# A change to a kernel

A Trainium2 kernel in raw Bass. Each change is traced through the code before it is run; then its result is given, and at the end why.

## The inputs

From the reference program:

~~~python
D_MODEL = 1024
BATCH = 1
SEQ = 512
DEPTH = 2
CTX_LEN = 256
GRID_W = 64
BLOCK = 128
WINDOW = 128
ROPE_BASE = 10000.0
EPS = 1e-6
N_MOD = 6
D_FF = 4 * D_MODEL
A_HEADS = 4
A_HEAD_DIM = D_MODEL // 8
A_WIDTH = A_HEADS * A_HEAD_DIM
A_GATES = 4 * A_HEADS
B_HEADS = 8
B_KV_HEADS = 2
B_HEAD_DIM = D_MODEL // 16
B_WIDTH = B_HEADS * B_HEAD_DIM
B_KV_WIDTH = B_KV_HEADS * B_HEAD_DIM
AB_IN = 4 * A_WIDTH + A_GATES + B_WIDTH + 2 * B_KV_WIDTH
AB_OUT = A_WIDTH + B_WIDTH
C_HEADS = 8
C_KV_HEADS = 2
C_HEAD_DIM = D_MODEL // 8
C_WIDTH = C_HEADS * C_HEAD_DIM
C_KV_WIDTH = C_KV_HEADS * C_HEAD_DIM
C_IN = C_WIDTH + 2 * C_KV_WIDTH
D_MIX = D_MODEL
HEAD_DIM = 64
A_WIDTH_2 = A_HEADS * HEAD_DIM
A_CHUNK = 128
B_DK = 64
B_DV = 64
B_WIDTH_2 = B_HEADS * B_DV
B_CONV = 4
B_CHUNK = 64
C_HEADS_2 = 4
C_DK = 32
C_DV = 64
C_KEY = C_HEADS_2 * C_DK
C_WIDTH_2 = C_HEADS_2 * C_DV
C_RANK = 16
C_TAU = 16.0
C_CHUNK = 64
D_FF_2 = 2816
ALPHA = (2.0 * DEPTH) ** 0.25
EPS_2 = 1e-5
def setup_inputs(seed=0):
    out = dict(first_inputs(seed))
    for name, value in second_inputs(seed + 1).items():
        if name != "x":
            out[name + "_2"] = value
    return out
def setup_inputs(seed=0):
    import zlib
    import numpy as np
    out = dict(_drawn_inputs(seed))
    spreads = {}
    factors = {'norm1_g': 3.129,
     'mlstm_norm_g': 8.0,
     'swa_q_norm_g': 8.0,
     'swa_k_norm_g': 8.0,
     'swa_sink': 8.0,
     'c_q_norm_g': 8.0,
     'c_k_norm_g': 8.0,
     'sgu_ln_g_2': 8.0,
     'sgu_ln_b_2': 57.543,
     'sgu_b_2': 3.502,
     'gdn_norm_g_2': 2.838,
     'gla_gate_b_2': 8.0,
     'gla_norm_g_2': 5.131}
    for name, (base, spread) in spreads.items():
        noise = np.random.default_rng([zlib.crc32(name.encode()), seed]).standard_normal(out[name].shape)
        drawn = base * np.exp(spread * noise) if base else spread * noise
        out[name] = __import__('jax').numpy.asarray(drawn.astype(out[name].dtype))
    for name, factor in factors.items():
        out[name] = (out[name] * factor).astype(out[name].dtype)
    return out
~~~

## The kernel

This version passes the check below. Parts that the changes do not touch are left out, as marked.

~~~python
from contextlib import ExitStack
import numpy as np
import concourse.bass as bass
from concourse import mybir
F32 = mybir.dt.float32
F32R = mybir.dt.float32r
ALU = mybir.AluOpType
ACT = mybir.ActivationFunctionType
AX = mybir.AxisListType.X
P = 128
D = 1024
KD = D // P
CTX = 256
SEQ = 512
TOK = CTX + SEQ
# ... lines 16 to 21 left out
ALPHA = 4.0 ** 0.25
NEG = -1e30
ALL = [(0, 384), (384, 768)]
LAT = [(256, 768)]
# ... lines 26 to 45 left out
    at, out = 0, {}
# ... lines 47 to 86 left out
def ftiles(w, cols, kt=KD):
# ... lines 88 to 102 left out
def ttiles(w, cols, kt=KD):
# ... lines 104 to 130 left out
class Signal:
    def __init__(self, sem):
        self.sem = sem
        self.seen = {}
    def at(self, who, k):
        return self.seen.get(who, 0) + k + 1
    def advance(self, who, n):
        self.seen[who] = self.seen.get(who, 0) + n
    def next(self, who, step=1):
        self.seen[who] = self.seen.get(who, 0) + step
        return self.seen[who]
class Out:
    def __init__(self, bank, ready, who, freed, reuse):
        self.bank, self.ready, self.who, self.freed, self.reuse = bank, ready, who, freed, reuse
class Banks:
    def __init__(self):
        self.n, self.done, self.user = 0, {"act": 0, "dve": 0}, [None] * 8
        self.first = 0
    def take(self, who):
        bank = self.first + self.n % (8 - self.first)
        self.n += 1
        self.done[who] += 1
        out = Out(bank, self.n, who, self.done[who], self.user[bank])
        self.user[bank] = (who, self.done[who])
        return out
def program(nc, xT_d, vec_d, shared_d, first_d, second_d, gup_d, sguw_d, sgub_d, crow_d, ada_d, w_d, out_d):
    with ExitStack() as ctx:
        def sb(name, cols):
            return ctx.enter_context(nc.sbuf_tensor(name, [P, cols], F32))
        def signal(name):
            return Signal(ctx.enter_context(nc.semaphore(name)))
# ... lines 162 to 165 left out
        XH = ctx.enter_context(nc.sbuf_tensor("XH", [P, 2 * KD, TOK], F32))
        X, H = XH[:, 0:KD, :], XH[:, KD:2 * KD, :]
        H_r = nc.alloc_sbuf_tensor_at("H_r", [P, KD, TOK], F32R, offset=nc.sbuf_base - KD * TOK * 4)
# ... lines 169 to 175 left out
        mods = ctx.enter_context(nc.sbuf_tensor("mods", [P, 2, 2, 48], F32))
        amul = ctx.enter_context(nc.sbuf_tensor("amul", [P, 2, 2, 2, 8], F32))
        cs = ctx.enter_context(nc.sbuf_tensor("cs", [P, 8, 2], F32))
        small = sb("small", 160)
        PS = ctx.enter_context(nc.psum_tensor("PS", [P, 8, 512], F32))
        def V(name, i=0, n=1):
            return vec[:, VOFF[name][0] + i:VOFF[name][0] + i + n]
        def C(name, i=0, n=P):
            if name in SHARED_AT:
                return con[:, SHARED_AT[name] + i:SHARED_AT[name] + i + n]
            at = FIRST_AT[name] if name in FIRST_AT else SECOND_AT[name]
            return con2[:, at + i:at + i + n]
        def area(at, *dims, of=arena):
            n = int(np.prod(dims))
            assert at + n <= ARENA, (at, n)
            a = of[:, at:at + n]
            if len(dims) == 2:
                return a.rearrange("p (a b) -> p a b", a=dims[0])
            if len(dims) == 3:
                return a.rearrange("p (a b c) -> p a b c", a=dims[0], b=dims[1])
            return a
# ... lines 197 to 206 left out
        evac = {"act": signal("evacuated_by_act"), "dve": signal("evacuated_by_dve")}
# ... lines 208 to 212 left out
        ada_done = signal("ada_products_ready")
        sq_ready = signal("squares_ready")
        sum_ready = signal("sums_ready")
        std_ready = signal("std_ready")
        norm_ready = signal("normed_ready")
        mean_used = signal("mean_used")
        affine_done = signal("norm_scaled")
# ... lines 220 to 226 stand in the diff
        def v_link(dve, ins):
            ins.then_inc(dve_step.sem, 1)
            dve.wait_ge(dve_step.sem, dve_step.next("dve"))
        def end_stage(eng, who):
            eng.drain().then_inc(stage.sem, 1)
            eng.wait_ge(stage.sem, stage.next(who, 3))
        class Weights:
# ... lines 234 to 255 left out
            at = RAW_SLABS
            order = []
            inputs = 0
        def split_up_to(dve, slab):
            while Splits.at < min(slab, N_SLABS):
                n = Splits.at
                dve.wait_ge(slab_loaded[n % RING].sem, 16 * (n // RING + 1))
# ... lines 263 to 295 stand in the diff
                    if o.reuse:
# ... lines 297 to 302 stand in the diff
                        w_hi, w_lo, last_of_slab = split_tiles(pe, t["n"])
                        for o, (lo, hi) in zip(t["outs"], t["segs"]):
                            x_hi, x_lo = t["rhs"](k, lo, hi)
                            for j, (w, x) in enumerate(((w_hi, x_hi), (w_hi, x_lo), (w_lo, x_hi))):
                                flags = dict(start=(k == 0 and j == 0), stop=(k == kt - 1 and j == 2))
                                if t["mode"] == "F":
                                    ins = pe.matmul(PS[:, o.bank, 0:hi - lo], w[:, 0, :], x, **flags)
                                else:
                                    ins = pe.matmul(PS[:, o.bank, 0:t["n"] * P], x, w.rearrange("p a b -> p (a b)"), **flags)
                            if k == kt - 1:
                                ins.then_inc(mm_done.sem, 1)
                        if last_of_slab:
                            if k == kt - 1:
# ... lines 316 to 324 stand in the diff
                t["last_slab"] = tiles[n - 1]["last_slab"]
            return tiles
        ada_loaded = [signal(f"ada_half_loaded{i}") for i in range(ADA_SLOTS)]
        ada_used = signal("ada_half_used")
        def ada_slot(n):
            return (rstd, mean, ada_extra)[n % ADA_SLOTS]
        def ada_fetch(act, n):
# ... lines 332 to 338 left out
        def ada_half(dve, n):
# ... lines 340 to 342 left out
            def summed(s, out):
                at = ada_col(l, m, s) + half
                return nc.vector.scalar_tensor_tensor(out=out, in0=w, scalar=1.0, in1=silu_rows[s][:, 512 * half:512 * half + 512],
                                                      op0=ALU.mult, op1=ALU.mult, accum_out=small[:, at:at + 1])
            if l == 0 or m < ADA_FIRST:
                v_link(dve, summed(1, scratch[:]))
            summed(0, w).then_inc(ada_used.sem, 1)
        def ada_close(dve, l, lo, hi):
            dve.wait_ge(ada_used.sem, 2 * ADA_LATER.index((l, hi - 1)) + 2)
            step = ada_col(l, lo + 1, 0) - ada_col(l, lo, 0)
            for s in range(step // 2):
                at, out = ada_col(l, lo, s), mods[:, l, s, lo:hi]
                parts = [small[:, at + f:at + f + step * (hi - lo - 1) + 1:step] for f in range(2)]
                v_link(dve, nc.vector.tensor_tensor(out, parts[0], parts[1], ALU.add))
                v_link(dve, nc.vector.tensor_tensor(out, out, V("ada_b", 48 * l + lo, hi - lo), ALU.add))
# ... lines 358 to 361 left out
        def gain(l, s, n):
            g = V("norm1_g" if n == 0 else "norm2_g", 8 * l, 8)
            return nc.vector.scalar_tensor_tensor(out=amul[:, l, s, n, :], in0=mods[:, l, s, 24 * n + 8:24 * n + 16],
                                                  scalar=1.0, in1=g, op0=ALU.add, op1=ALU.mult)
        def ada_over(tiles, halves, per):
            for i, n in enumerate(halves):
                tiles[i // per].setdefault("ada_load", []).append(n)
                tiles[i // per + 1].setdefault("ada_sum", []).append(n)
            return -(-len(halves) // per) + 1
        def gemm_evac(eng, who, tiles):
            for i, t in enumerate(tiles + [dict(late=None), dict(late=None)]):
                if who == "act" and i >= 2 and tiles[i - 2]["late"]:
                    tiles[i - 2]["late"](eng)
                if i >= len(tiles):
                    continue
# ... lines 377 to 383 stand in the diff
                    for n in t.get("ada_sum", []):
# ... lines 385 to 390 stand in the diff
                        width = hi - lo if t["mode"] == "F" else t["n"] * P
# ... lines 392 to 397 stand in the diff
        def planned(n):
            Planned.at += n
            return (Planned.at - 1) // SLAB
        def ftile(rhs, segs, who, ev, kt=KD, post=None, late=None):
            return dict(mode="F", n=1, kt=kt, segs=segs, rhs=rhs, ev=ev, post=post, late=late, outs=[banks.take(who) for _ in segs],
                        last_slab=planned(kt))
        def ttile(rhs, toks, n, who, ev):
            return dict(mode="T", n=n, kt=KD, segs=[(P * t, P * t + P) for t in toks], rhs=rhs, ev=ev, post=None, late=None,
                        outs=[banks.take(who) for _ in toks], last_slab=planned(KD * n))
        XHI = area(18464, KD, TOK, of=arena_r)
        XHI2 = area(20480, KD, SEQ, of=arena_r)
# ... lines 409 to 417 left out
        def split_tiles_of(src, second, segs):
            Fresh.need = []
            for k in range(KD):
# ... lines 421 to 423 left out
        def split_dve(src, second, segs):
            def fn(dve):
                for k in range(KD):
# ... lines 427 to 431 left out
        def copy_act(dst, scale=1.0):
            def ev(eng, ps, lo, hi):
                return nc.scalar.activation(dst(lo, hi), ps, ACT.Copy, scale=scale)
            return ev
        def func_act(dst, func):
            def ev(eng, ps, lo, hi):
                return nc.scalar.activation(dst(lo, hi), ps, func)
            return ev
        def copy_dve(dst):
            def ev(eng, ps, lo, hi):
                return nc.vector.tensor_copy(dst(lo, hi), ps)
            return ev
        def streams(lo, hi):
            return [(s, max(lo, a), min(hi, b)) for s, a, b in ((1, 0, CTX), (0, CTX, TOK)) if max(lo, a) < min(hi, b)]
        scratch = sb("scratch", 512)
        diags = scratch
        rstd = sb("rstd", 512)
        mean = sb("mean", 512)
        ada_extra = sb("ada_extra", 512)
        silu_ctx = sb("silu_ctx", D)
        silu_rows = (con2[:, FIRST_AT["cos128"]:FIRST_AT["cos128"] + D], silu_ctx[:])
        def root(i):
            return mean if i == 1 else rstd
# ... lines 455 to 460 stand in the diff
                nc.scalar.activation(r, r, ACT.Exp, scale=-0.5).then_inc(std_ready.sem, 1)
# ... lines 462 to 471 stand in the diff
            a_link(act, ins)
            for i in range(len(segs)):
                power(i)
            for k in range(KD):
                for lo, hi in segs:
                    act.wait_ge(norm_ready.sem, norm_ready.next("act"))
                    affine(act, k, lo, hi).then_inc(affine_done.sem, 1)
        def norm_pe(pe, segs):
            for i, (lo, hi) in enumerate(segs):
                for k in range(KD):
                    pe.wait_ge(sq_ready.sem, sq_ready.next("pe"))
# ... lines 483 to 493 stand in the diff
                high_part(xhi(centred, k, lo, hi), (X if centred else H)[:, k, lo:hi]).then_inc(xhi_ready.sem, 1)
                Splits.order.append(("input", Splits.inputs))
                Splits.inputs += 1
# ... lines 497 to 502 stand in the diff
                    high(parts[n - 2][0], *segs[parts[n - 2][1]])
            for k, i in parts[-2:]:
                high(k, *segs[i])
        tmp_sq = area(0, KD, TOK)
        def modulate(l, n):
            def affine(act, k, lo, hi):
                for s, a, b in streams(lo, hi):
                    ins = nc.scalar.activation(H[:, k, a:b], H[:, k, a:b], ACT.Identity,
                                               bias=mods[:, l, s, 24 * n + k:24 * n + k + 1], scale=amul[:, l, s, n, k:k + 1])
                return ins
            return affine
        def layer_norm_affine(name, l):
            def affine(act, k, lo, hi):
                return nc.scalar.activation(X[:, k, lo:hi], H[:, k, lo:hi], ACT.Identity, bias=V(name + "_b", 8 * l + k),
                                            scale=V(name + "_g", 8 * l + k))
# ... lines 518 to 521 left out
        def ada_act(act):
            act.dma_start(con[:], shared_d).then_inc(loaded.sem, 16)
            act.dma_start(con2[:, 0:FIRST_AT["cos128"]], first_d[:, 0:FIRST_AT["cos128"]]).then_inc(loaded.sem, 16)
            act.dma_start(X[:], xT_d.rearrange("(k p) t -> p k t", p=P)).then_inc(loaded.sem, 16)
# ... lines 526 to 528 left out
            nc.scalar.activation(cs[:, :, 0], V("c", 0, 8), ACT.Silu)
            nc.scalar.activation(cs[:, :, 1], V("c_ctx", 0, 8), ACT.Silu).then_inc(silu_c.sem, 1)
# ... lines 531 to 536 left out
        def ada_pe(pe):
            pe.wait_ge(silu_c.sem, 1)
            for i in range(N_ADA):
                for k in range(KD):
                    w, last_of_slab = raw_tiles(pe, 4)
                    ins = pe.matmul(PS[0:2, 2 + i, :], cs[:, k, :], w.rearrange("p a b -> p (a b)"), start=(k == 0), stop=(k == KD - 1))
                    if last_of_slab:
                        if k == KD - 1:
# ... lines 545 to 550 left out
            for m in range(ADA_FIRST):
                ins = pe.transpose(PS[:, 0, 2 * m:2 * m + 2], ada_rows[0:2, P * m:P * m + P], C("ident")[0:2, 0:2])
            ins.then_inc(ada_done.sem, 1)
        def ada_dve(dve):
# ... lines 555 to 557 left out
            for s in range(2):
                v_link(dve, nc.vector.tensor_tensor(mods[:, 0, s, 0:ADA_FIRST],
                                                    PS[:, 0, 0:2 * ADA_FIRST].rearrange("p (m s) -> p m s", s=2)[:, :, s],
                                                    V("ada_b", 0, ADA_FIRST), ALU.add))
# ... lines 562 to 565 left out
        def head_norm(items, at):
# ... lines 567 to 571 left out
            def act_fn(act):
                for g in range(0, len(items), per):
                    group = range(g, min(g + per, len(items)))
                    for i in group:
                        if i >= HSQ:
                            act.wait_ge(hn_sum.sem, hn_sum.at("act", i - HSQ))
                        nc.scalar.activation(sq[i % HSQ][:, 0:width(items[i])], items[i][0], ACT.Square).then_inc(hn_sq.sem, 1)
# ... lines 579 to 590 left out
            def pe_fn(pe):
                for i, it in enumerate(items):
# ... lines 593 to 595 left out
                    pe.matmul(PS[:, i % 8, 0:width(it)], C(it[2]), sq[i % HSQ][:, 0:width(it)], start=True, stop=True).then_inc(hn_sum.sem, 1)
# ... lines 597 to 610 left out
        def rope(tiles, d, at):
            def pe_fn(pe):
                for i, t in enumerate(tiles):
                    if i >= 4:
                        pe.wait_ge(rope_used.sem, rope_used.at("pe", i - 4))
                    pe.matmul(PS[:, i % 4, :], C(f"rot{d}"), t, start=True, stop=True).then_inc(rope_rot.sem, 1)
# ... lines 617 to 631 left out
        def attention(groups, scale, p_at, pt_at, by_diagonal):
# ... lines 633 to 683 left out
            def dve_fn(dve):
                for i in range(n + 1):
# ... lines 686 to 700 left out
                    if i >= 1:
# ... lines 702 to 707 left out
                        if by_diagonal:
                            if u >= 3:
                                dve.wait_ge(at_t.sem, at_t.at("dve", u - 3))
                            nc.vector.tensor_scalar(diag(u), C("ident"), col(u, 5), None, ALU.mult).then_inc(at_n.sem, 1)
# ... lines 712 to 717 left out
            def act_fn(act):
                for i in range(n + 4):
# ... lines 720 to 728 left out
                    if 2 <= i < n + 2:
# ... lines 730 to 735 left out
                        kt = len(key_tiles(g))
                        src = PS[:, 4:6, :].rearrange("p a b -> p (a b)")[:, 0:kt * P].rearrange("p (a b) -> p a b", a=kt)
                        nc.scalar.activation(turned[gi % 2][:, 0:kt, j * P:j * P + P], src, ACT.Copy).then_inc(at_tc.sem, 1)
# ... lines 739 to 773 left out
        def out_plan(l, segs):
            banks.first = 2
            tiles = with_sums([ftile(x_h, segs, "dve", residual(l, 16, m)) for m in range(KD)], "squares")
            banks.first = 0
            return together(tiles, 2 if len(segs) == 2 else 4)
        def split_hidden(h_hi, h, h_lo):
            def post(dve, o, lo, hi):
                dve.wait_ge(evac[o.who].sem, o.freed)
                v_link(dve, high_part(h_hi(lo, hi), h(lo, hi)))
                nc.vector.tensor_tensor(h_lo(lo, hi), h(lo, hi), h_hi(lo, hi).bitcast(F32), ALU.subtract).then_inc(hidden_ready.sem, 1)
# ... lines 784 to 794 left out
        def mlp_plans(l, segs):
# ... lines 796 to 798 left out
            h_hi, h, h_lo = area(0, n, w, of=arena_r), area(n * w, n, w), area(n * w, n, w, of=arena_r)
# ... lines 800 to 807 left out
            for q in range(PARTS[l]):
# ... lines 809 to 811 left out
                down = ([ftile(lambda k, lo, hi: (h_hi[:, k, lo - off:hi - off], h_lo[:, k, lo - off:hi - off]), segs, "dve",
                               residual(l, 40, m), kt=n) for m in range(KD)])
                out += down_tiles(with_sums(down, "squares") if l == 0 and q == PARTS[l] - 1 else down, len(segs), n)
# ... lines 815 to 829 left out
        def gates_act(act):
# ... lines 831 to 834 left out
            nc.scalar.activation(T1, T1, ACT.Ln, bias=V("one")[0:64]).then_inc(gate_act.sem, 1)
# ... lines 836 to 839 left out
        def gates_dve(dve):
# ... lines 841 to 851 left out
            nc.vector.tensor_tensor(g_, g_, F_, ALU.subtract).then_inc(gate_rows.sem, 1)
# ... lines 853 to 882 left out
        def mlstm_pe(pe):
# ... lines 884 to 900 left out
            for n, (i, s) in enumerate(STEPS):
# ... lines 902 to 909 left out
                for d in range(2):
                    a, b, _ = reach(d, s, lo, hi)
                    for u in range(a // P, b // P):
                        first = 0 if d == 0 or lo else u
# ... lines 914 to 917 left out
        def mlstm_act(act):
            def squares(i):
# ... lines 920 to 923 left out
            for n, (i, s) in enumerate(STEPS):
# ... lines 925 to 929 left out
                for d in range(2):
                    a, b, q = reach(d, s, lo, hi)
                    bias = gt[:, s, d, h:h + 1]
# ... lines 933 to 941 left out
        def mlstm_dve(dve):
# ... lines 943 to 951 left out
            def divide(i):
# ... lines 953 to 955 left out
                sums = PS[:, 4:8, :].rearrange("p (d b) (u c) -> p d b u c", d=2, u=2)
# ... lines 957 to 1013 left out
        def dup_pe(pe):
            for n in range(2):
                for j, (a, b) in enumerate(ALL):
                    ins = pe.matmul(PS[:, 2 * n + j, 0:b - a], C(f"dup{n}"), kb[:, a:b], start=True, stop=True)
            ins.then_inc(dup_ready.sem, 1)
        def dup_act(act):
            act.wait_ge(dup_ready.sem, 1)
            for n in range(2):
                for j, (a, b) in enumerate(ALL):
                    nc.scalar.activation(kd[:, n, a:b], PS[:, 2 * n + j, 0:b - a], ACT.Copy)
        def b_groups():
            out = []
            for blk in range(NT):
# ... lines 1027 to 1032 left out
                for kv in range(2):
                    heads = [4 * kv + j for j in range(4)]
                    half = [64 * (h % 2) for h in heads]
                    def put(ps, kv=kv, blk=blk):
                        for par in range(2):
                            ins = nc.scalar.activation(H[64 * par:64 * par + 64, 4 + 2 * kv:6 + 2 * kv, blk * P:blk * P + P],
                                                       ps[:, par::2, :], ACT.Copy)
                        return ins
                    out.append(dict(q=[qb[o:o + 64, h // 2, blk * P:blk * P + P] for h, o in zip(heads, half)],
                                    k=[kd[o:o + 64, kv, :] for o in half], v=lambda kt, kv=kv: vb[:, kt, 64 * kv:64 * kv + 64],
                                    lat=lat, masks=masks, sinks=[V("sink", h) for h in heads], put=put, m=64))
# ... lines 1044 to 1046 left out
        kc = area(4096, 2, TOK)
        vc = area(5632, 6, 256)
        def c_plan():
            t = [ftile(x_h, LAT, "act", copy_act(to_lat(qc[:, m, :]))) for m in range(8)]
            t += [ftile(x_h, ALL, "dve", copy_dve(to(kc[:, m, :]))) for m in range(2)]
# ... lines 1052 to 1055 left out
        qk_norm_c = head_norm([(qc[:, m, :], qc[:, m, :], "ones", 1.0 / P, "eps1", V("c_q"), None) for m in range(8)]
                              + [(kc[:, m, a:b], kc[:, m, a:b], "ones", 1.0 / P, "eps1", V("c_k"), None) for m in range(2) for a, b in ALL], 18432)
        rope_c = rope([qc[:, m, :] for m in range(8)] + [kc[:, m, CTX:TOK] for m in range(2)], 128, 18432)
        def c_groups():
            out = []
            for blk in range(NLT):
                for kv in range(2):
                    def put(ps, kv=kv, blk=blk):
                        return nc.scalar.activation(H[:, 4 * kv:4 * kv + 4, CTX + blk * P:CTX + blk * P + P], ps, ACT.Copy)
                    out.append(dict(q=[qc[:, 4 * kv + j, blk * P:blk * P + P] for j in range(4)], k=[kc[:, kv, :]] * 4,
                                    v=lambda kt, kv=kv: vc[:, kt, P * kv:P * kv + P], lat=(CTX, TOK), masks=[], sinks=None, put=put, m=P))
# ... lines 1067 to 1078 left out
        XL = X[:, :, CTX:TOK]
        Y = H[:, :, CTX:TOK]
        def ffn_plans(l):
            n = FF2 // P // PARTS[2]
            h_hi, h, h_lo = area(0, n, SEQ, of=arena_r), area(n * SEQ, n, SEQ), area(n * SEQ, n, SEQ, of=arena_r)
            out = []
            banks.first = 2
            for q in range(PARTS[2]):
                up = []
                for m in range(n):
# ... lines 1089 to 1105 stand in the diff
            return out
        cv, cv_done = signal("convolved"), signal("silu_of_conv_done")
        def conv_dve(l, t):
            y, x = area(SC + 2048 + 512 * (t % 4), 512), qkv[:, t, :]
            tap = [V("conv", 48 * l + 12 * i + t) for i in range(4)]
            def post(dve, o, lo, hi):
                dve.wait_ge(evac[o.who].sem, o.freed)
# ... lines 1113 to 1127 left out
        def in_plan(l):
# ... lines 1129 to 1131 left out
            for i, d in enumerate(dsts):
                if i < 4:
                    t.append(ftile(x_x, LAT, "act", func_act(to_lat(d), ACT.Gelu_apprx_tanh)))
                elif i < 16:
                    t.append(ftile(x_x, LAT, "act", copy_act(to_lat(d)), post=conv_dve(l, i - 4), late=conv_act(i - 4)))
                elif i < 20 or i in (24, 25):
                    t.append(ftile(x_x, LAT, "act", func_act(to_lat(d), ACT.Silu)))
                else:
                    t.append(ftile(x_x, LAT, "dve", copy_dve(to_lat(d))))
            t.append(ttile(x_x, range(NCT, NT), 2, "act", copy_act(lambda lo, hi: vg[:, lo // P - NCT, :])))
            return together(t, 4)
# ... lines 1143 to 1150 stand in the diff
            banks.first = 0
            return together(tiles, 4)
        sg_mean, sg_sq, sg_std, sg_v, sg_t, sg_tc, sg_z, sg_w = (signal(n) for n in (
            "sgu_centred", "sgu_squares", "sgu_std", "sgu_v_normed", "sgu_v_turned", "sgu_v_token_major", "sgu_mixed", "sgu_w_masked"))
        wsT = area(SC, 4, P)
        bs_row = area(SC + 512, 512)
        gup = area(SC + 1024, P)
        vt = area(SC + 1536, 4, 256)
        sq2 = area(SC + 2560, 2, 512)
        def sgu_act(act):
            act.wait_ge(sg_mean.sem, sg_mean.next("act"))
            for t in range(2):
                ins = nc.scalar.activation(sq2[:, t, :], vp_[:, t, :], ACT.Square)
            ins.then_inc(sg_sq.sem, 1)
            act.wait_ge(sg_t.sem, sg_t.next("act"))
            a_link(act, nc.scalar.activation(rstd[:], PS[:, 1, :], ACT.Ln, bias=V("eps2"), scale=1.0 / 256))
            nc.scalar.activation(rstd[:], rstd[:], ACT.Exp, scale=-0.5).then_inc(sg_std.sem, 1)
# ... lines 1168 to 1170 left out
        def sgu_pe(pe):
            for t in range(2):
                ins = pe.matmul(PS[:, 0, :], C("ones"), vp_[:, t, :], start=(t == 0), stop=(t == 1))
            ins.then_inc(sg_z.sem, 1)
            pe.wait_ge(sg_sq.sem, sg_sq.next("pe"))
            for t in range(2):
                ins = pe.matmul(PS[:, 1, :], C("ones"), sq2[:, t, :], start=(t == 0), stop=(t == 1))
            ins.then_inc(sg_t.sem, 1)
            pe.wait_ge(sg_v.sem, sg_v.next("pe"))
            for n in range(NLT):
                for t in range(2):
                    ins = pe.transpose(PS[:, 2 + n // 2, 256 * (n % 2) + P * t:256 * (n % 2) + P * t + P],
                                       vp_[:, t, P * n:P * n + P], C("ident"))
# ... lines 1184 to 1186 left out
            for h in range(4):
                o = 64 * (h % 2)
                for n in range(NLT):
                    dst = PS[o:o + 64, 4 + h // 2, P * n:P * n + P]
                    pe.matmul(dst, vt[:, n, 64 * h:64 * h + 64], wsT[:, h, :], start=True, stop=False)
                    ins = pe.matmul(dst, C("ones")[0:1, 0:64], bs_row[0:1, P * h:P * h + P], start=False, stop=True)
            ins.then_inc(sg_z.sem, 1)
        def sgu_dve(dve, l):
            dve.wait_ge(small_loaded.sem, 64 + 48 * l)
            nc.vector.tensor_tensor(wsT, wsT, C("m_ge").unsqueeze(1).to_broadcast([P, 4, P]), ALU.mult).then_inc(sg_w.sem, 1)
            dve.wait_ge(sg_z.sem, sg_z.next("dve"))
            v_link(dve, nc.vector.tensor_scalar(mean[:], PS[:, 0, :], 1.0 / 256, None, ALU.mult))
            for t in range(2):
                ins = nc.vector.tensor_tensor(vp_[:, t, :], vp_[:, t, :], mean[:], ALU.subtract)
# ... lines 1201 to 1203 left out
            for t in range(2):
                v_link(dve, nc.vector.tensor_tensor(vp_[:, t, :], vp_[:, t, :], rstd[:], ALU.mult))
                ins = nc.vector.tensor_scalar(vp_[:, t, :], vp_[:, t, :], V("sgu_g", 2 * l + t), V("sgu_b", 2 * l + t), ALU.mult, ALU.add)
# ... lines 1207 to 1215 left out
        gtg = small[:, 48:56]
# ... lines 1217 to 1222 left out
        def gla_act(act, l):
            act.wait_ge(ga_low.sem, ga_low.next("act"))
            a_link(act, nc.scalar.activation(bc, PS[:, 0, :], ACT.Identity, bias=V("gla_gb", l)))
            a_link(act, nc.scalar.activation(qd_, bc, ACT.Abs))
            a_link(act, nc.scalar.activation(qd_, qd_, ACT.Exp, scale=-1.0))
            nc.scalar.activation(qd_, qd_, ACT.Ln, bias=V("one")).then_inc(ga_log.sem, 1)
# ... lines 1229 to 1235 left out
        def gla_dve(dve, l):
# ... lines 1237 to 1241 left out
            nc.vector.tensor_tensor(kdec.rearrange("p (c t) -> p c t", t=64), b3[:, :, 63:64].to_broadcast([P, 8, 64]), b3,
                                    ALU.subtract).then_inc(ga_cum.sem, 1)
# ... lines 1244 to 1253 left out
            for h in range(4):
                dve.wait_ge(ga_s.sem, ga_s.next("dve"))
                nc.vector.tensor_tensor(pTg[:, :, P * h:P * h + P], PS[:, GS[h], :].rearrange("p (n t) -> p n t", n=4),
                                        C("m_gla").unsqueeze(1).to_broadcast([P, 4, P]), ALU.mult).then_inc(ga_pt.sem, 1)
# ... lines 1258 to 1296 left out
        def rows_act(act, l):
# ... lines 1298 to 1303 left out
            nc.scalar.activation(small[0:8, 56:57], V("a_log", l)[0:8], ACT.Exp).then_inc(gr_exp.sem, 1)
# ... lines 1305 to 1310 left out
        def rows_dve(dve, l):
# ... lines 1312 to 1319 left out
            nc.vector.tensor_tensor(s1.rearrange("p (c t) -> p c t", t=P), r3[:, :, P - 1:P].to_broadcast([8, 4, P]), r3,
                                    ALU.subtract).then_inc(gr_rows.sem, 1)
# ... lines 1322 to 1378 left out
        def solve_pe(pe):
            for p in range(4):
                if p >= 1:
                    pe.wait_ge(so_kb.sem, so_kb.at("pe", p - 1))
                pe.matmul(PS[:, 0, :], C("selp", P * p)[0:8], R4[0:8, :], start=True, stop=True).then_inc(so_beta.sem, 1)
# ... lines 1384 to 1499 left out
        S = area(11264, 4, P)
# ... lines 1501 to 1508 left out
        def rec_pe(pe):
# ... lines 1510 to 1516 left out
            for p in range(4):
                if p >= 2:
                    pe.wait_ge(re_qd.sem, re_qd.next("pe"))
                pe.matmul(PS[:, 1 + p % 2, :], C("selp", P * p)[0:8], egx[0:8, :], start=True, stop=True).then_inc(re_eg.sem, 1)
# ... lines 1521 to 1545 left out
            re_gtx.advance("pe", 1)
        def rec_act(act):
# ... lines 1548 to 1555 left out
            re_o.advance("act", 4)
        def rec_dve(dve):
# ... lines 1558 to 1562 left out
            for n in range(4):
                if n >= 1:
                    dve.wait_ge(re_w.sem, re_w.next("dve"))
                    nc.vector.tensor_tensor(rr, vtok[:, n, :], PS[:, 0, :], ALU.subtract).then_inc(re_r.sem, 1)
                if n < 3:
                    dve.wait_ge(re_s.sem, re_s.next("dve"))
                    blocks_of = C("blk64").unsqueeze(1).to_broadcast([P, 4, P])
# ... lines 1570 to 1579 left out
        gdn_norm = [head_norm([(Y[:, 2 + p, :], Y[:, 2 + p, :], "blk64", 1.0 / 64, "eps2", V("gdn_g", l), zp[:, p, :]) for p in range(4)], SC)
# ... lines 1581 to 1589 left out
                act.dma_start(gup[0:16, :], gup_d[l]).then_inc(small_loaded.sem, 16)
            return fn
        stages = []
        def add(pe=None, act=None, dve=None, barrier=True):
            stages.append((pe, act, dve, barrier))
        def add_gemm(tiles, before=None):
            tiles[0]["input_ready"] = (xlo_ready, Fresh.need)
            def act_fn(e):
# ... lines 1598 to 1604 stand in the diff
                if before:
                    before(e)
                norm_dve(e, segs, centred)
            add(None if summed else lambda e: norm_pe(e, segs),
                lambda e: norm_act(e, segs, eps, centred, affine, summed), dve_fn, barrier=last)
            split_tiles_of(X if centred else H, centred, segs)
        def add_split(src, second, segs):
            add(None, None, split_dve(src, second, segs), barrier=False)
            split_tiles_of(src, second, segs)
        add(ada_pe, ada_act, ada_dve)
        add_norm(ALL, "eps1", False, modulate(0, 0), summed=False, before=lambda e: split_up_to(e, RAW_SLABS + 3))
# ... lines 1616 to 1623 left out
        add_split(H, False, ALL)
# ... lines 1625 to 1628 left out
        add_gemm(c_plan(), before=rope_act)
# ... lines 1630 to 1632 left out
        add_split(H, False, LAT)
        add_gemm(out_plan(1, LAT))
        add_norm(LAT, "eps1", False, modulate(1, 1))
        add_gemm(mlp_plans(1, LAT))
        add_split(X, True, LAT)
        for l in range(2):
            add_gemm(ffn_plans(l), before=second_loads(l))
            add_norm(LAT, "eps2", True, layer_norm_affine("ln1", l))
# ... lines 1641 to 1649 left out
            add_split(H, True, LAT)
            add_gemm(mix_plan())
            add_norm(LAT, "eps2", True, layer_norm_affine("ln2", l))
            add_gemm(ffn_plans(l))
            add_norm(LAT, "eps2", True, layer_norm_affine("ln3", l), last=(l == 1))
        block = ctx.enter_context(nc.Block())
        @block.tensor
        def _(pe):
            for pe_part, _, _, barrier in stages:
                if pe_part:
                    pe_part(pe)
                if barrier:
                    end_stage(pe, "pe")
        @block.scalar
        def _(act):
            for _, act_part, _, barrier in stages:
                if act_part:
                    act_part(act)
                if barrier:
                    end_stage(act, "act")
        @block.vector
        def _(dve):
            for _, _, dve_part, barrier in stages:
                if dve_part:
                    dve_part(dve)
                if barrier:
                    end_stage(dve, "dve")
        @block.gpsimd
        def _(pool):
            for kind, n in Splits.order:
                if kind == "slab":
                    slot = n % RING
                    pool.wait_ge(hi_ready.sem, n - RAW_SLABS + 1)
                    nc.gpsimd.tensor_tensor(ring_lo[:, slot, :, :], ring[:, slot, :, :], ring_hi[:, slot, :, :].bitcast(F32),
                                            ALU.subtract).then_inc(lo_ready.sem, 1)
                else:
                    src, x_hi, x_lo = split_inputs[n]
                    pool.wait_ge(xhi_ready.sem, n + 1)
                    nc.gpsimd.tensor_tensor(x_lo, src, x_hi.bitcast(F32), ALU.subtract).then_inc(xlo_ready.sem, 1)
        @block.sync
        def _(sp):
# ... lines 1691 to 1696 left out
            sp.wait_ge(stage.sem, 3 * sum(barrier for _, _, _, barrier in stages))
            sp.dma_start(out_d.rearrange("(k p) t -> p k t", p=P), X[:, :, CTX:TOK]).then_inc(stored.sem, 16)
            sp.wait_ge(stored.sem, 16)
def kernel(**inputs):
# ... lines 1701 to 1726 left out
        for c, n, at in pieces:
# ... lines 1728 to 1743 left out
    shared, first, second = consts()
# ... lines 1745 to 1749 left out
    ins, args = {}, []
# ... lines 1751 to 1758 left out
~~~

## The check

Each version is built for the chip and then run in the instruction-level simulator with its race detector on. The run must end, and the outputs must be finite and agree with the reference within bounds. A version can fail by a data race, a semaphore race, a deadlock, NaN or inf, wrong values, a read of memory that it has not written, or a refusal by the build. The simulator fills memory that was never written with NaN and refuses most reads of bytes that still belong to an earlier tile.

## Change 1, to the kernel above

~~~diff
--- before.py
+++ after.py
@@ -220,7 +220,9 @@
         xhi_ready = signal("input_high_parts_ready")
         xlo_ready = signal("input_low_parts_ready")
         hidden_ready = signal("hidden_low_parts_ready")
-        tile_sq, tile_sq_used = signal("tile_squares_ready"), signal("tile_squares_used")
+        tile_sq, tile_acc = signal("tile_squares_ready"), signal("tile_squares_added")
+        part_add, part_sum = signal("tiles_added"), signal("tile_sums_ready")
+        first_mean, first_used, var_ready = signal("first_mean_summed"), signal("first_mean_copied"), signal("variance_ready")
         def a_link(act, ins):
             ins.then_inc(act_step.sem, 1)
             act.wait_ge(act_step.sem, act_step.next("act"))
@@ -263,33 +265,98 @@
                 high_part(ring_hi[:, n % RING, :, :], ring[:, n % RING, :, :]).then_inc(hi_ready.sem, 1)
                 Splits.order.append(("slab", n))
                 Splits.at += 1
+        def sq_buf(t, m, lo, hi):
+            if t["sums"] == "mean":
+                return area(16384 + 512 * m, 512)
+            return area(12288 + TOK * m, TOK)[:, lo:hi]
+        def first_mean_pe(pe):
+            pe.wait_ge(part_sum.sem, part_sum.next("pe"))
+            pe.matmul(PS[:, 1, :], C("ones"), scratch[:], start=True, stop=True).then_inc(first_mean.sem, 1)
         def row_sums_pe(pe, t):
-            for i, (o, (lo, hi)) in enumerate(zip(t["outs"], t["segs"])):
-                flags = dict(start=(t["m"] == 0), stop=(t["m"] == KD - 1))
-                if t["sums"] == "mean":
-                    pe.wait_ge(evac["dve"].sem, o.freed)
-                    pe.matmul(PS[:, 1, 0:hi - lo], C("ones"), X[:, t["m"], lo:hi], **flags)
-                else:
-                    pe.wait_ge(tile_sq.sem, tile_sq.next("pe"))
-                    pe.matmul(PS[:, i, 0:hi - lo], C("ones"), sq_buf(t, i)[:, 0:hi - lo], **flags).then_inc(tile_sq_used.sem, 1)
-        def sq_buf(t, i):
-            return area(16384 + 512 * ((t["m"] * len(t["segs"]) + i) % 4), 512)
+            if t["sums"] == "mean":
+                (o,), ((lo, hi),) = t["outs"], t["segs"]
+                pe.wait_ge(part_sum.sem, part_sum.next("pe"))
+                pe.wait_ge(first_used.sem, first_used.next("pe"))
+                pe.matmul(PS[:, 1, :], C("ones"), scratch[:], start=True, stop=False)
+                pe.wait_ge(tile_acc.sem, tile_acc.next("pe", KD - 2))
+                pe.matmul(PS[:, 0, :], C("ones"), sq_buf(t, 0, lo, hi), start=True, stop=False)
+                pe.wait_ge(evac["dve"].sem, o.freed)
+                pe.matmul(PS[:, 1, :], C("ones"), X[:, t["m"], lo:hi], start=False, stop=True).then_inc(sum_ready.sem, 1)
+                pe.wait_ge(tile_sq.sem, tile_sq.next("pe", KD))
+                pe.matmul(PS[:, 0, :], C("ones"), sq_buf(t, t["m"], lo, hi), start=False, stop=True).then_inc(sum_ready.sem, 1)
+                return
+            n = len(t["segs"])
+            for i, (lo, hi) in enumerate(t["segs"]):
+                pe.wait_ge(tile_acc.sem, tile_acc.at("pe", (KD - 3) * n + i))
+                pe.matmul(PS[:, i, 0:hi - lo], C("ones"), sq_buf(t, 0, lo, hi), start=True, stop=False)
+            for i, (lo, hi) in enumerate(t["segs"]):
+                pe.wait_ge(tile_sq.sem, tile_sq.at("pe", (KD - 1) * n + i))
+                pe.matmul(PS[:, i, 0:hi - lo], C("ones"), sq_buf(t, t["m"], lo, hi), start=False, stop=True).then_inc(sum_ready.sem, 1)
+            tile_acc.advance("pe", (KD - 2) * n)
+            tile_sq.advance("pe", KD * n)
         def squares_act(act, t):
-            for i, (o, (lo, hi)) in enumerate(zip(t["outs"], t["segs"])):
-                j = t["m"] * len(t["segs"]) + i
+            m = t["m"]
+            if m == KD - 2:
+                nc.scalar.activation(small[:, 159:160], V("one"), ACT.Ln)
+            if t["sums"] == "mean":
+                for k in range(KD - 3) if m == KD - 4 else range(m, m + 1) if m >= KD - 3 else ():
+                    act.wait_ge(mean_used.sem, mean_used.next("act"))
+                    buf = sq_buf(t, k, *t["segs"][0])
+                    nc.scalar.activation(buf, buf, ACT.Square).then_inc(tile_sq.sem, 1)
+                return
+            for o, (lo, hi) in zip(t["outs"], t["segs"]):
                 act.wait_ge(evac["dve"].sem, o.freed)
-                if j >= 4:
-                    act.wait_ge(tile_sq_used.sem, tile_sq_used.at("act", j - 4))
-                nc.scalar.activation(sq_buf(t, i)[:, 0:hi - lo], X[:, t["m"], lo:hi], ACT.Square).then_inc(tile_sq.sem, 1)
-            if t["m"] == KD - 1:
-                tile_sq_used.advance("act", KD * len(t["segs"]))
+                nc.scalar.activation(sq_buf(t, m, lo, hi), X[:, m, lo:hi], ACT.Square).then_inc(tile_sq.sem, 1)
+        def square_sums(dve, t, ms):
+            n = len(t["segs"])
+            for m in ms:
+                for i, (lo, hi) in enumerate(t["segs"]):
+                    dve.wait_ge(tile_sq.sem, tile_sq.at("dve", m * n + i))
+                    if m >= 2:
+                        dve.wait_ge(tile_acc.sem, tile_acc.at("dve", (m - 2) * n + i))
+                    acc = sq_buf(t, 0, lo, hi)
+                    nc.vector.tensor_tensor(acc, acc, sq_buf(t, m, lo, hi), ALU.add).then_inc(tile_acc.sem, 1)
+            if KD - 2 in ms:
+                tile_sq.advance("dve", n * KD)
+                tile_acc.advance("dve", n * (KD - 2))
+        def sums_ahead_dve(dve, t):
+            m = t["m"]
+            if t["sums"] == "squares":
+                if m >= 2:
+                    square_sums(dve, t, [m - 1])
+                return
+            if m == KD - 3:
+                (lo, hi), = t["segs"]
+                dve.wait_ge(first_mean.sem, first_mean.next("dve"))
+                nc.vector.tensor_scalar(ada_extra[:], PS[:, 1, :], 1.0 / D, None, ALU.mult)
+                nc.vector.tensor_scalar(mean[:], PS[:, 1, :], 2.0 / D, None, ALU.mult).then_inc(first_used.sem, 1)
+                dve.wait_ge(first_used.sem, first_used.next("dve"))
+                for k in range(m):
+                    nc.vector.tensor_tensor(sq_buf(t, k, lo, hi), X[:, k, lo:hi], mean[:], ALU.subtract).then_inc(mean_used.sem, 1)
+            if m == KD - 1:
+                square_sums(dve, t, [KD - 3, KD - 2])
+        def sums_dve(dve, t):
+            m = t["m"]
+            if t["sums"] == "squares":
+                return
+            (o,), ((lo, hi),) = t["outs"], t["segs"]
+            dve.wait_ge(evac["dve"].sem, o.freed)
+            if m in (1, 5):
+                ins = nc.vector.tensor_tensor(scratch[:], X[:, m - 1, lo:hi], X[:, m, lo:hi], ALU.add)
+            if m in (2, 3, 6):
+                dve.wait_ge(part_add.sem, part_add.next("dve"))
+                ins = nc.vector.tensor_tensor(scratch[:], scratch[:], X[:, m, lo:hi], ALU.add)
+            if m in (1, 2, 5):
+                ins.then_inc(part_add.sem, 1)
+            if m in (3, 6):
+                ins.then_inc(part_sum.sem, 1)
+            if m >= KD - 3:
+                nc.vector.tensor_tensor(sq_buf(t, m, lo, hi), X[:, m, lo:hi], mean[:], ALU.subtract).then_inc(mean_used.sem, 1)
+            if m == KD - 2:
+                square_sums(dve, t, range(1, KD - 3))
         def gemm_pe(pe, tiles):
-            at, summed = 0, 0
+            at = 0
             while at < len(tiles):
-                for t in tiles[summed:max(summed, at - 1)]:
-                    if "sums" in t:
-                        row_sums_pe(pe, t)
-                summed = max(summed, at - 1)
                 unit = tiles[at:at + tiles[at].get("together", 1)]
                 at += len(unit)
                 for o in [o for t in unit for o in t["outs"]]:
@@ -297,6 +364,8 @@
                         pe.wait_ge(evac[o.reuse[0]].sem, o.reuse[1])
                 kt = unit[0]["kt"]
                 for k in range(kt):
+                    if k == 2 and unit[0].get("sums") == "mean" and unit[0]["m"] == KD - 3:
+                        first_mean_pe(pe)
                     if "input_ready" in unit[0]:
                         pe.wait_ge(unit[0]["input_ready"][0].sem, unit[0]["input_ready"][1][k])
                     for t in unit:
@@ -316,9 +385,8 @@
                                 Weights.used.append((mm_done, t["outs"][-1].ready))
                             else:
                                 used_up(ins)
-            for t in tiles[summed:]:
-                if "sums" in t:
-                    row_sums_pe(pe, t)
+            if "sums" in tiles[-1]:
+                row_sums_pe(pe, tiles[-1])
         def together(tiles, n):
             tiles[0]["together"] = n
             for t in tiles[:n]:
@@ -377,7 +445,7 @@
                 if who == "act":
                     for n in t.get("ada_load", []):
                         ada_fetch(eng, n)
-                if who == "act" and t.get("sums") == "squares":
+                if who == "act" and "sums" in t:
                     squares_act(eng, t)
                 if who == "dve":
                     split_up_to(eng, t["last_slab"] + 3)
@@ -385,6 +453,8 @@
                         ada_half(eng, n)
                     if "ada_close" in t:
                         ada_close(eng, *t["ada_close"])
+                    if "sums" in t:
+                        sums_ahead_dve(eng, t)
                 for o, (lo, hi) in zip(t["outs"], t["segs"]):
                     if o.who == who:
                         eng.wait_ge(mm_done.sem, o.ready)
@@ -392,6 +462,8 @@
                         t["ev"](eng, PS[:, o.bank, 0:width], lo, hi).then_inc(evac[who].sem, 1)
                     if who == "dve" and t["post"]:
                         t["post"](eng, o, lo, hi)
+                if who == "dve" and "sums" in t:
+                    sums_dve(eng, t)
         banks = Banks()
         class Planned:
             at = RAW_SLABS * SLAB
@@ -455,6 +527,8 @@
         def norm_act(act, segs, eps, centred, affine, summed):
             def log(i):
                 lo, hi = segs[i]
+                if centred:
+                    return nc.scalar.activation(rstd[:], rstd[:], ACT.Ln, bias=V(eps))
                 return nc.scalar.activation(root(i)[:, 0:hi - lo], PS[:, i, 0:hi - lo], ACT.Ln, bias=V(eps), scale=1.0 / D)
             def power(i):
                 r = root(i)[:, 0:segs[i][1] - segs[i][0]]
@@ -462,10 +536,12 @@
             if not summed:
                 for lo, hi in segs:
                     for k in range(KD):
-                        if centred:
-                            act.wait_ge(mean_used.sem, mean_used.next("act"))
-                        nc.scalar.activation(tmp_sq[:, k, lo:hi], (H if centred else X)[:, k, lo:hi], ACT.Square).then_inc(sq_ready.sem, 1)
+                        nc.scalar.activation(tmp_sq[:, k, lo:hi], X[:, k, lo:hi], ACT.Square).then_inc(sq_ready.sem, 1)
                 nc.scalar.activation(small[:, 159:160], V("one"), ACT.Ln)
+            if centred:
+                sum_ready.advance("act", 2)
+                act.wait_ge(var_ready.sem, var_ready.next("act"))
+            else:
                 act.wait_ge(sum_ready.sem, sum_ready.next("act", len(segs)))
             for i in range(len(segs)):
                 ins = log(i)
@@ -483,11 +559,24 @@
                     ins = pe.matmul(PS[:, i, 0:hi - lo], C("ones"), tmp_sq[:, k, lo:hi], start=(k == 0), stop=(k == KD - 1))
                 ins.then_inc(sum_ready.sem, 1)
         def norm_dve(dve, segs, centred):
+            def centre(k):
+                (lo, hi), = segs
+                return nc.vector.tensor_tensor(H[:, k, lo:hi], X[:, k, lo:hi], mean[:], ALU.subtract)
             if centred:
-                (lo, hi), = segs
-                v_link(dve, nc.vector.tensor_scalar(mean[:, 0:hi - lo], PS[:, 1, 0:hi - lo], 1.0 / D, None, ALU.mult))
-                for k in range(KD):
-                    nc.vector.tensor_tensor(H[:, k, lo:hi], X[:, k, lo:hi], mean[:, 0:hi - lo], ALU.subtract).then_inc(mean_used.sem, 1)
+                dve.wait_ge(sum_ready.sem, sum_ready.next("dve"))
+                v_link(dve, nc.vector.scalar_tensor_tensor(out=scratch[:], in0=PS[:, 1, :], scalar=1.0 / D, in1=ada_extra[:],
+                                                           op0=ALU.mult, op1=ALU.subtract))
+                v_link(dve, nc.vector.tensor_tensor(scratch[:], scratch[:], scratch[:], ALU.mult))
+                dve.wait_ge(sum_ready.sem, sum_ready.next("dve"))
+                nc.vector.scalar_tensor_tensor(out=rstd[:], in0=PS[:, 0, :], scalar=1.0 / D, in1=scratch[:],
+                                               op0=ALU.mult, op1=ALU.subtract).then_inc(var_ready.sem, 1)
+                v_link(dve, nc.vector.scalar_tensor_tensor(out=mean[:], in0=PS[:, 1, :], scalar=1.0 / D, in1=ada_extra[:],
+                                                           op0=ALU.mult, op1=ALU.add))
+                for k in range(4):
+                    ins = centre(k)
+                v_link(dve, ins)
+            else:
+                sum_ready.advance("dve", len(segs))
             dve.wait_ge(std_ready.sem, std_ready.next("dve", len(segs)))
             def high(k, lo, hi):
                 dve.wait_ge(affine_done.sem, affine_done.next("dve"))
@@ -497,6 +586,8 @@
             parts = [(k, i) for k in range(KD) for i in range(len(segs))]
             for n, (k, i) in enumerate(parts):
                 lo, hi = segs[i]
+                if centred and k >= 4:
+                    v_link(dve, centre(k))
                 nc.vector.tensor_tensor(H[:, k, lo:hi], (H if centred else X)[:, k, lo:hi], root(i)[:, 0:hi - lo],
                                         ALU.mult).then_inc(norm_ready.sem, 1)
                 if n >= 2:
@@ -1089,17 +1180,15 @@
                     a = ftile(x_x, LAT, "act", lambda eng, ps, lo, hi, m=m: nc.scalar.activation(h[:, m, :], ps, ACT.Silu))
                     def times(eng, ps, lo, hi, m=m, gate_out=a["outs"][0]):
                         eng.wait_ge(evac["act"].sem, gate_out.freed)
-                        return nc.vector.tensor_tensor(h[:, m, :], h[:, m, :], ps, ALU.mult)
+                        return nc.vector.scalar_tensor_tensor(out=h[:, m, :], in0=h[:, m, :], scalar=0.5, in1=ps, op0=ALU.mult, op1=ALU.mult)
                     up += [a, ftile(x_x, LAT, "dve", times, post=split_hidden(*(
                         lambda lo, hi, m=m, part=part: part[:, m, :] for part in (h_hi, h, h_lo))))]
-                def half_add(m, first):
+                def add_to(m, first):
                     def ev(eng, ps, lo, hi):
-                        if first:
-                            v_link(eng, nc.vector.tensor_scalar(X[:, m, lo:hi], X[:, m, lo:hi], ALPHA, None, ALU.mult))
-                        return nc.vector.scalar_tensor_tensor(out=X[:, m, lo:hi], in0=ps, scalar=0.5, in1=X[:, m, lo:hi],
+                        return nc.vector.scalar_tensor_tensor(out=X[:, m, lo:hi], in0=X[:, m, lo:hi], scalar=ALPHA if first else 1.0, in1=ps,
                                                               op0=ALU.mult, op1=ALU.add)
                     return ev
-                down = [ftile(lambda k, lo, hi: (h_hi[:, k, :], h_lo[:, k, :]), LAT, "dve", half_add(m, q == 0), kt=n)
+                down = [ftile(lambda k, lo, hi: (h_hi[:, k, :], h_lo[:, k, :]), LAT, "dve", add_to(m, q == 0), kt=n)
                         for m in range(KD)]
                 out += (together(up, 4) if q == 0 else up) + down_tiles(with_sums(down, "mean") if q == PARTS[2] - 1 else down, 1, n)
             banks.first = 0
@@ -1143,8 +1232,8 @@
         def mix_plan():
             def ev_for(m):
                 def ev(eng, ps, lo, hi):
-                    v_link(eng, nc.vector.tensor_scalar(X[:, m, lo:hi], X[:, m, lo:hi], ALPHA, None, ALU.mult))
-                    return nc.vector.tensor_tensor(X[:, m, lo:hi], X[:, m, lo:hi], ps, ALU.add)
+                    return nc.vector.scalar_tensor_tensor(out=X[:, m, lo:hi], in0=X[:, m, lo:hi], scalar=ALPHA, in1=ps,
+                                                          op0=ALU.mult, op1=ALU.add)
                 return ev
             banks.first = 2
             tiles = with_sums([ftile(x_x, LAT, "dve", ev_for(m)) for m in range(KD)], "mean")
@@ -1598,7 +1687,7 @@
                 if before:
                     before(e)
                 gemm_evac(e, "act", tiles)
-            add(lambda e: gemm_pe(e, tiles), act_fn, lambda e: gemm_evac(e, "dve", tiles))
+            add(lambda e: gemm_pe(e, tiles), act_fn, lambda e: gemm_evac(e, "dve", tiles), barrier="sums" not in tiles[-1])
         def add_norm(segs, eps, centred, affine, summed=True, before=None, last=False):
             summed = summed and not centred
             def dve_fn(e):
~~~

### Trace

1. The diff, hunk by hunk.
 - Signals: `tile_sq_used` goes; `tile_acc`, `part_add`, `part_sum`, `first_mean`, `first_used`, `var_ready` come.
 - Helpers: `sq_buf` moves (mean 16384+512m, squares 12288+768m). `row_sums_pe` and `squares_act` are rewritten. `square_sums`, `sums_ahead_dve`, `sums_dve`, `first_mean_pe` are new, on scratch, mean, ada_extra, the `sq_buf` areas and bank 1.
 - `gemm_pe`: one mid-tile call at m=5, k=2; row sums only after the last tile.
 - `gemm_evac`: three hooks.
 - `norm_act`, `norm_dve`: variance comes from `var_ready`, and centring moves later.
 - `ffn_plans`, `mix_plan`: 0.5 moves into h, ALPHA into one fused instruction.
 - `add_gemm`: no barrier when the last tile has sums.

2. Mean algebra. scratch holds X0+..+X3, and bank 1 gets S1. `ada_extra` = S1/D and `mean` = 2·S1/D, the mean c of the first half of the features. Bank 1 is then restarted with X4+X5+X6, plus X7, giving S2. In the norm, scratch = S2/D − S1/D, which is true mean − c. It is squared and taken from PS0/D = E[(x−c)²], leaving the variance. The final mean is S2/D + S1/D. Ln drops its 1/D scale because rstd already holds the variance. This agrees. Since c is an estimate of the mean, cancellation is mild.

3. scratch links. m=1 writes and incs `part_add` to 1; m=2 waits 1, incs 2; m=3 waits 2, incs `part_sum` to 1; m=5 incs `part_add` to 3; m=6 waits 3, incs `part_sum` to 2. Can m=5 overwrite scratch under PE's first matmul? DVE has already passed `dve.wait_ge(first_mean.sem, ...)` in `sums_ahead_dve` of m=5. Closed. X reads follow the `o.freed` wait.

4. Bank 1. DVE reads it twice and incs `first_used` on the second read. PE waits `first_used` before its start=True matmul. PSUM rules in the Trainium skill make a same-bank, same-quadrant overlap of two engines an error; here the semaphore separates them. Gemm tiles use banks 2 to 7 (`banks.first = 2`), so the call at k=2 leaves the open accumulation alone. Later, DVE reads bank 1 after the first `sum_ready` while PE may write bank 0, a different bank.

5. Deadlock around `first_mean`? PE at tile 5, k=2 waits for DVE's m=3 addition, which needs only tiles 0 to 3. DVE at m=5 needs tile 4 evacuated and PE at tile 5, k=2. ACT at m=4 waits for five `mean_used`, produced by DVE at m=5. DVE at m=6 then waits for squares 0 to 4. No cycle. The call requires unit[0] to be m=5. `mix_plan` groups `together(tiles, 4)`, so tile 5 is alone. `down_tiles` is left out; its grouping cannot be read.

6. Counts, mean mode. `mean_used`: 5 at m=5 ahead, then 1 each at m=5, 6, 7, total 8. ACT takes range(5) at m=4 and one each after, total 8. `tile_acc`: range(1,5) at m=6 gives 4, [5,6] at m=7 gives 2; PE waits for 6. `tile_sq` gives 8, PE waits for 8, DVE advances 8. `sum_ready`: two incs, two DVE waits, ACT advances 2. Consistent.

7. Counts, squares mode with n segments. Squares m=0..7 give 8n. DVE at tile m adds m−1 for m=2..7, giving 6n. The add of m has index (m−1)n+i and waits for (m−2)n+i, its predecessor. PE waits for 5n+i, the add of m=6, then for the square at 7n+i. Two segments: index 10 and 11 of 12. PE incs `sum_ready` n times, ACT waits n, DVE advances n. The unsummed norm also incs once per segment. Consistent.

8. ACT and DVE in squares mode with ada work. DVE at tile i finishes `ada_half` before waiting on square i−1; ACT's square i−1 needs evacuation i−1 and the fetch at tile i−1. That fetch depends on sums DVE does no later than tile i−1, if slots recycle as loads in tile i and sums in tile i+1 suggest. No cycle is visible; `ada_fetch` is left out.

9. Removed barrier. Does the norm overwrite anything still read? ACT's rstd write (root 0) follows `sum_ready`, which follows DVE adds issued after every `ada_half` of the stage; the Trainium skill describes the VectorE queue as strict FIFO. H is rewritten only after `sum_ready` (directly or through `std_ready`), and PE matmuls complete in program order, so H_r and XHI reads are finished. The next gemm waits `input_ready`, which lies behind DVE, ACT and Pool of the norm, so reading of banks 0 and 1 has ended.

10. Stage accounting: `3 * sum(barrier ...)` counts booleans, and all three engines skip the same stage. Fine.

11. Norm, centred. `centre(0..3)` is v_linked; k≥4 is v_linked just before its multiply. ACT overwrites X[k] only after `norm_ready` k, which follows centre k. scratch is rewritten after PE's sum, whose matmul on scratch came earlier. mean, rstd and ada_extra are each written before use; ada_extra sits before the `first_used` increment in queue order. Closed.

12. Fused arithmetic. `add_to` forms X·ALPHA + ps for q=0, X + ps later, and h carries 0.5, so the sum is unchanged. Each `scalar_tensor_tensor` has one PSUM input, as VectorE requires. `activation` on SBUF in place is legal.

13. Space and overlap. Mean buffers cover 16384..20480 and meet XHI2 at 20480 without crossing; squares cover 12288..18432, below XHI at 18464. FFN h uses 2·n·512; with n = 11 (if PARTS[2] is 2) it ends at 11264. Question: `second_loads(l)` puts gup at SC+1024 before `ffn_plans(l)`, and `sgu_dve` uses wsT at SC afterwards. Are these inside 16384..20480? SC is left out. conv buffers reach SC+4096 during `in_plan`, which reads XHI2, so SC is at most 16384. The 27 feature tiles and the 1024 columns of vg pack into 14848, which suggests SC near 14848 and loads ending near 16000, below the buffers. SC = 16384 would destroy them. This stays open but leans safe.

14. The dummy Ln into small[159] now runs in gemm stages, one of them with ada accumulations. `ada_col` is left out; a clash needs its top column to be 159. Nothing printed shows one.

15. Forecast. No fault was established. The riskiest new access is scratch and bank 1 shared between DVE and PE mid-gemm, closed by the `first_mean` and `first_used` waits. The residual risks are the unseen SC, `down_tiles` and `ada_col`. The change is expected to pass.

Verdict before the run: it passes the check (chance of passing: 75 in 100).

### Result

The version failed with a data race.

~~~text
PsumBankConflict: PSUM bank conflict (core 0): DVE READ(PS) and the earlier PE WRITE(PS) both use PSUM bank 0, partitions 0-31, and nothing orders them: the earlier instruction is PE instruction #9377 and engine DVE is only synchronized with PE instructions through #9376.
Prior Instruction I-10606 :  PE Matmult wait:S[squares_ready]>=17 out=[dt.float32@PS_set:[[4096, 128], [1, 512]]] in=[dt.float32@arena_set+256:[[24608, 128], [1, 512]], dt.float32@con_set+128:[[640, 128], [1, 128]]] start_tensor_calc=True stop_tensor_calc=False tile_size=(128, 128) tile_position=(0, 0) 
Current Instruction I-25851 : DVE TensorScalarPtr wait:S[sums_ready]>=9 out=[dt.float32@rstd_set:[[512, 128], [1, 512]]] in=[dt.float32@PS_set:[[4096, 128], [1, 512]], 0.0009765625, dt.float32@scratch_set:[[512, 128], [1, 512]]] op0=AluOpType.mult reverse0=False op1=AluOpType.subtract reverse1=False apply_transpose=False is_tensor_scalar_addr=False is_scalar_tensor_tensor=True is_tensor_tensor_scan=False negate_second_output=False  update:S[variance_ready]++1
~~~

## Trying a fix

The message has DVE's `var_ready` instruction waiting for `sums_ready` 9 and reading bank 0, while PE #9377, a matmul waiting for `squares_ready` 17, writes it. That matmul is `norm_pe`'s k=0: its operand at arena+256 is `tmp_sq[:, 0, 256:768]`, and the first norm used squares 1 to 16. `add_norm` still has `summed = summed and not centred`, so a centred norm squares X again and sums it on PE. The rewritten `row_sums_pe` already supplies both sums, likely counts 8 and 9, with #9376 the second. DVE waits for those two, and nothing holds PE back from restarting bank 0. `norm_pe` also adds a third `sum_ready` increment, which no engine's count includes. A centred norm must use the finished sums; dropping the stale line removes `norm_pe` and the squares together. Another wait would keep the redundant sum.

~~~diff
--- before.py
+++ after.py
@@ -1690,5 +1690,4 @@
             add(lambda e: gemm_pe(e, tiles), act_fn, lambda e: gemm_evac(e, "dve", tiles), barrier="sums" not in tiles[-1])
         def add_norm(segs, eps, centred, affine, summed=True, before=None, last=False):
-            summed = summed and not centred
             def dve_fn(e):
                 if before:
~~~

Centred calls keep the default `summed=True`, so no PE write to bank 0 follows the two row sums before the norm reads them, and `sum_ready` rises by two against two DVE waits and ACT's advance of 2. The first norm still passes `summed=False`. No new access is added. The first FFN's mean path already ran through its sums; the remaining risk is a hidden fault in later stages, chiefly the unseen `SC` against the buffers at 16384 to 20480. Chance of passing: 85 in 100.

The patched version passed the check.

The pass confirms that the stray producer was the fault and that no second failure stood behind it in the simulator; the patched version was not run on a chip. The patch cures the fault and adds no ordering. It gives up only a sum that the new centred norm does not need, its squares, and a dummy `Ln` that `squares_act` already issues at `m == KD - 2`; it gives up no part of the change. The counts 8 and 9 rest partly on norms in left-out lines, as the try's "likely" says.

## Why change 1 failed

Two engines that touch one PSUM bank and quadrant need ordering; the Trainium skill's page on PSUM gives the rule, and the check enforces it. On a chip, by that page, an overlap raises `PSUM_COLLISION` and gives wrong data. By the code, a finished `norm_pe` would also leave raw squares of `X` where shifted squares are expected. Before the change, `norm_pe` was the centred norm's only producer of sums of squares, and ACT read bank 0 after its increment.

The trace in hindsight. Step 6 went wrong: "`sum_ready`: two incs, two DVE waits, ACT advances 2. Consistent." It assumed that `row_sums_pe` was the only producer in a centred norm. With the third increment, later `sum_ready` waits could also be met early (not run).

Step 4 allowed PE to write bank 0 during DVE's bank 1 read, but did not ask what PE could write during DVE's own bank 0 read. Step 9 looked only at the next gemm as a later writer of banks 0 and 1; `norm_pe` comes before it and does not wait for DVE's read. Step 2's variance holds only if nothing rewrites bank 0 first.

Step 7 noted that "The unsummed norm also incs once per segment" without asking which norms are unsummed. No step visited `summed = summed and not centred`, which stands in the last hunk's trailing context, at the head of `add_norm`. Substituting `centred=True` there, then reading `add(None if summed else ...)`, would have shown the stray producer. Step 11 called the centred norm "Closed" without looking at bank 0, and step 15 named scratch and bank 1 as the riskiest access when bank 0 was the one left open.

To carry over. When a change moves a reduction from one stage to another, evaluate the flag that selects the old producer for each kind of call, and count every increment of the shared semaphore and every writer of the bank, unchanged context lines included.
